# A change to a kernel

A Trainium2 kernel in raw Bass. Each change is traced through the code before it is run; then its result is given, and at the end why.

## The inputs

From the reference program:

~~~python
D_MODEL = 2048
BATCH = 1
SEQ = 256
DEPTH = 1
HEAD_DIM = 64
N_HEADS_SWA = 16
N_KV_SWA = 2
N_HEADS_FOX = 16
WINDOW = 128
BLOCK = 128
D_FF = 5632
CONV_WIDTH = 3
EPS = 1e-6
D_SWA = N_HEADS_SWA * HEAD_DIM
D_KV_SWA = N_KV_SWA * HEAD_DIM
D_FOX = N_HEADS_FOX * HEAD_DIM
D_MIX = D_SWA + D_FOX
D_IN = D_SWA + 2 * D_KV_SWA + 3 * D_FOX + N_HEADS_FOX
CTX_LEN = 256
GRID_W = 64
N_Q_HEADS = D_MODEL // (2 * HEAD_DIM)
N_KV_HEADS = N_Q_HEADS // 4
ATTN_WIDTH = N_Q_HEADS * HEAD_DIM
KV_WIDTH = N_KV_HEADS * HEAD_DIM
POOL_WINDOWS = (2, 4, 8, 16)
POOL_GROUPS = len(POOL_WINDOWS)
POOL_WIDTH = D_MODEL - ATTN_WIDTH
POOL_GROUP_DIM = POOL_WIDTH // POOL_GROUPS
MIX_WIDTH = ATTN_WIDTH + POOL_WIDTH
IN_WIDTH = ATTN_WIDTH + 2 * KV_WIDTH + POOL_WIDTH
D_FF_2 = 4 * D_MODEL
ROPE_BASE = 10000.0
N_MOD = 6
NEG_INF = -1e30
_drawn_inputs = setup_inputs
def setup_inputs(seed=0):
    out = dict(first_inputs(seed))
    for name, value in second_inputs(seed + 1).items():
        if name != "x":
            out[name + "_2"] = value
    return out
def setup_inputs(seed=0):
    import zlib
    import numpy as np
    out = dict(_drawn_inputs(seed))
    spreads = {}
    factors = {'conv_b': 3.515,
     'ctx_2': 6.005,
     'norm_attn_w_2': 8.0,
     'norm_mlp_w_2': 8.0,
     'b_ada_2': 2.928,
     'attn_sink_2': 8.0,
     'pool_scale_2': 4.858,
     'final_norm_w_2': 2.91}
    for name, (base, spread) in spreads.items():
        noise = np.random.default_rng([zlib.crc32(name.encode()), seed]).standard_normal(out[name].shape)
        drawn = base * np.exp(spread * noise) if base else spread * noise
        out[name] = __import__('jax').numpy.asarray(drawn.astype(out[name].dtype))
    for name, factor in factors.items():
        out[name] = (out[name] * factor).astype(out[name].dtype)
    return out
~~~

## The kernel

This version passes the check below. Parts that the changes do not touch are left out, as marked.

~~~python
from contextlib import ExitStack
import numpy as np
import concourse.bass as bass
from concourse import mybir
F32 = mybir.dt.float32
F32R = mybir.dt.float32r
ALU = mybir.AluOpType
ACT = mybir.ActivationFunctionType
AX_X = mybir.AxisListType.X
P = 128
TOK = 256
NB = TOK // P
D = 2048
KT = D // P
DH = 64
SCALE = DH ** -0.5
EPS = 1e-6
# ... lines 18 to 20 left out
STEPK = 2
# ... lines 22 to 25 left out
GV = N // 2
# ... lines 27 to 53 left out
FIRST_LOAD, FIRST_EVAC = {}, {}
_l = _e = 0
for _name, _n, _per in PHASES:
    FIRST_LOAD[_name], FIRST_EVAC[_name] = _l, _e
# ... lines 58 to 62 left out
def constants():
# ... lines 64 to 76 left out
    for b in range(NB):
        q = b * P + p
        t[:, C_MASK + b * N:C_MASK + b * N + TOK] = np.where(np.abs(q - c) <= 128, 0.0, NEG)
        for rc, pos in enumerate((q // 64, q % 64)):
            ang = (pos.astype(np.float32) * freq[None, :]).astype(np.float32)
            for half in range(2):
                at = b * DH + rc * 32 + half * 16
# ... lines 84 to 88 left out
        lo, hi = np.clip(q - w // 2, 0, TOK), np.clip(q - w // 2 + w, 0, TOK)
        pool[:, g, :] = ((s >= lo) & (s < hi)) / (hi - lo).astype(np.float32) - (s == q)
    return t, np.ascontiguousarray(pool.reshape(NB, P, len(WINDOWS) * TOK).transpose(1, 0, 2))
def build(nc, a):
    ctx = ExitStack()
    base = (nc.sbuf_base + 63) // 64 * 64
    top = [base]
    at = {}
    def region(name, size):
        at[name] = top[0]
        top[0] += size
    KB_ = 1024
# ... lines 101 to 124 left out
    h_hi = place("h_hi", [P, KT, TOK], "h", dt=F32R)
    h_lo = place("h_lo", [P, KT, TOK], "h", 16 * KB_, F32R)
# ... lines 127 to 175 left out
    gains = small("gains", [P, 120])
# ... lines 177 to 179 left out
    adac = small("adac", [P, 8, KT])
    silu = small("silu", [P, 2, KT])
    comb = small("comb", [P, KT])
# ... lines 183 to 185 left out
    ssq = small("ssq", [P, 8])
    xx = small("xx", [P, NB])
    dots = small("dots", [P, 2, NB, 4])
    sums = small("sums", [P, 4])
    unused = small("unused", [P, 1])
    rstd = small("rstd", [P, 4])
    rstdx = small("rstdx", [P, NB])
    rstdc = small("rstdc", [P, NB])
    sq = small("sq", [P, NB, 4])
# ... lines 195 to 208 left out
    T = ctx.enter_context(nc.psum_tensor("T", [P, 4, N], F32))
    def sem(name):
        return ctx.enter_context(nc.semaphore(name))
# ... lines 212 to 215 left out
    hi_ready, lo_ready, step_done = sem("hi_ready"), sem("lo_ready"), sem("step_done")
    bank_evac = sem("bank_evac")
# ... lines 218 to 226 left out
    squared, mean_ready, root_ready, rstd_ready = sem("squared"), sem("mean_ready"), sem("root_ready"), sem("rstd_ready")
    xn_act, xn_dve, prep_turned, tmp_act, tmp_dve, prep_hi, h_ready = (
        sem("xn_act"), sem("xn_dve"), sem("prep_turned"), sem("tmp_act"), sem("tmp_dve"), sem("prep_hi"), sem("h_ready"))
    x_new, crossed, block_done = sem("x_new"), sem("crossed"), sem("block_done")
# ... lines 231 to 246 left out
    ada_rows = nc.dram_tensor("ada_rows", (1, D), F32, kind="Internal").ap()
# ... lines 248 to 252 left out
    w_up2, w_down2 = tiles(a["w_mlp_up_2"][0]), tiles(a["w_mlp_down_2"][0])
    w_ada = tiles(a["w_ada_2"][0])
    def tokens(t):
        return t[0].rearrange("(b p) n -> p b n", p=P)
# ... lines 257 to 266 stand in the diff
        return T[:, q % 4, :]
    def split_tmp(q):
        return conv[:, 2 * (q % 2):2 * (q % 2) + 2, :].rearrange("p a b -> p (a b)")
    def pair_of(t, q):
        return t[:, 2 * q:2 * q + 2, :].rearrange("p a b -> p (a b)")
    def twice(src, n):
        return src.rearrange("p (g d) -> p g d", d=DH).unsqueeze(2).broadcast_to([P, n, 2, DH])
# ... lines 274 to 282 left out
    NARROW = 7
    def qk1(t, n=1):
        return qk1a[:, t:t + n, :] if t < 12 else qk1b[:, t - 12:t - 12 + n, :]
    def tt(pair):
        return T[:, 2 * pair:2 * pair + 2, :].rearrange("p a (j n) -> p (a j) n", n=TOK)
    block = ctx.enter_context(nc.Block())
    @block.sync
    def _(sp):
        def x_piece(g):
            sp.dma_start(x[:, :, g * N:g * N + N], tokens(a["x"])[:, :, g * N:g * N + N]).then_inc(x_in[g], 16)
        def load(l, src, d=0):
            for half in range(2):
# ... lines 295 to 297 left out
                for k in range(2):
                    if len(src.shape) == 4:
                        dst, part = raw[:, s % 8, :, GV * k:GV * k + GV], src[:, STEPK * half:STEPK * half + STEPK, k, :]
                    else:
                        dst, part = raw[:, s % 8, k, 0:src.shape[2]], src[:, STEPK * half + k, :]
                    sp.dma_start(dst, part).then_inc(raw_full[s % 8], 16)
# ... lines 304 to 350 left out
        for b in range(NB):
            for half in range(2):
                cols = slice(half * 1024, half * 1024 + 1024)
# ... lines 354 to 358 left out
    def _(pool):
        rows = [a["c_2"][0], a["c_ctx_2"], a["pre_mix_g"][0], a["grp_swa_g"][0], a["grp_fox_g"][0], a["pre_ffn_g"][0],
# ... lines 361 to 395 left out
        def load_row(src):
            pool.dma_start(row[:], src.broadcast_to([P, D])).then_inc(row_full, 16)
        pool.dma_start(tab1[:], a["table"][:, C_TRI:C_MASK]).then_inc(tab1_in, 16)
        ada(0)
        pool.wait_ge(step_done, 2 * FIRST_LOAD["out1"] - 3)
        pool.memset(vx1[:, :, :, DH:PV], 1.0).then_inc(v_ones, 1)
        pool.wait_ge(bank_evac, FIRST_EVAC["out1"])
# ... lines 403 to 407 left out
        pool.wait_ge(squared, SQUARED["out1b"])
        load_row(a["post_mix_g"])
        pool.wait_ge(prep_turned, PREP["out1"] + UNITS)
# ... lines 411 to 422 left out
        pool.wait_ge(h_ready, PREP["in2"] + UNITS)
        pool.dma_start(tab2[:], a["table"][:, C_MASK:C_END]).then_inc(tab2_in, 16)
        pool.wait_ge(bank_evac, FIRST_EVAC["in2"] + 6)
        pool.memset(vx2[:], 1.0).then_inc(v_ones, 1)
        pool.wait_ge(bank_evac, FIRST_EVAC["out2"])
# ... lines 428 to 433 left out
        pool.dma_start(final_row[:], a["final_norm_w_2"].rearrange("(a n) -> a n", a=1).broadcast_to([P, D])).then_inc(final_in, 16)
        pool.memset(ada_acc5[:], 0.0).then_inc(y_zero, 1)
        pool.wait_ge(bank_evac, FIRST_EVAC["mlp2"])
        load_row(a["b_ada_2"][:, 5 * D:6 * D])
        pool.wait_ge(prep_turned, PREP["up2"] + UNITS)
# ... lines 439 to 441 left out
    def _(act):
# ... lines 443 to 445 left out
        def square(src, total, out=junk):
            if taken[0]:
                act.wait_ge(squared, taken[0])
            act.activation(out[:], src, ACT.Square, accum_out=total).then_inc(squared, 1)
            taken[0] += 1
        def squares(g, src, out=junk, sums=sq):
# ... lines 452 to 459 stand in the diff
            def scale(q):
                cols = slice(q * UCOLS, q * UCOLS + UCOLS)
                act.activation(dst[:, 0, cols], src[:, 0, cols], ACT.Copy, scale=r(q)).then_inc(xn_act, 1)
            return scale
# ... lines 464 to 478 stand in the diff
                k = 2 * q + j
                ins = act.activation(split_tmp(q)[:, TOK * j:TOK * j + TOK], bank(q)[:, TOK * j:TOK * j + TOK], ACT.Identity,
# ... lines 481 to 487 stand in the diff
                act.wait_ge(step_done, s - 3 + d)
            act.activation(w_hi[:, s % 4, :, 0:width], raw[:, s % 8, :, 0:width],
                           ACT.Copy).then_inc(hi_ready, 1)
        def his(s, n, d=0):
# ... lines 492 to 502 left out
        def evac(dst, parity, func=ACT.Copy, width=N, s=None, d=0, scaled=False):
            act.wait_ge(step_done, s + d)
            for b in range(NB):
                scale = rstdx[:, b:b + 1] if scaled else 1.0
                act.activation(dst(b), G[:, 2 * parity + b, 0:width], func, scale=scale).then_inc(bank_evac, 1)
# ... lines 508 to 510 left out
        s0 = 2 * FIRST_LOAD["in1"]
# ... lines 512 to 522 left out
        act.activation(silu[:].rearrange("p a b -> p (a b)"), gains[:, 0:32], ACT.Exp, scale=-1.0).then_inc(silu_e, 1)
# ... lines 524 to 539 left out
        s0 = 2 * FIRST_LOAD["in1"]
        def in1_evac(n):
            width = W_IN1 - 8 * N if n == NARROW else N
# ... lines 543 to 556 left out
        act.wait_ge(rstd_ready, STAT["in1"] + 1)
# ... lines 558 to 585 left out
        def exps1(j):
            for i in range(2):
                n = 2 * j + i
                act.wait_ge(masked, n + 1)
                act.activation(sm1[:, n % 4, 0:P], sm1[:, n % 4, 0:P], ACT.Exp, scale=-1.0,
                               bias=nm[:, j % 4, 2 * i:2 * i + 1])
                act.activation(sm1[:, n % 4, P:3 * P], sm1[:, n % 4, P:3 * P], ACT.Exp, scale=-1.0,
                               bias=nm[:, j % 4, 2 * i + 1:2 * i + 2]).then_inc(p_ready, 1)
# ... lines 594 to 600 left out
        for j in range(HEADS):
# ... lines 602 to 604 left out
            act.activation(pt1[:, 2 * j % 4, :], T[:, 0, 0:3 * P], ACT.Copy).then_inc(pt_act, 1)
# ... lines 606 to 613 left out
        s0 = 2 * FIRST_LOAD["out1"]
        scale = scale_rows(o1, o1, lambda q: rstd[:, q // 4 * NB:q // 4 * NB + 1])
        root("out1a")
        act.wait_ge(rstd_ready, STAT["out1a"] + 1)
# ... lines 618 to 623 left out
        root("out1b", NB)
        act.wait_ge(rstd_ready, STAT["out1b"] + 1)
# ... lines 626 to 628 left out
        high("out1", 4, gains[:, GRP:], h_hi)
        high("out1", 5, gains[:, GRP:], h_hi)
        hi(s0 + 4)
        high("out1", 6, gains[:, GRP:], h_hi)
        high("out1", 7, gains[:, GRP:], h_hi)
        hi(s0 + 5)
        for c in range(4):
            if c == 0:
                his(s0 + 6, 5)
            else:
                body(s0 + 8 * c, n=7 if c == 3 else 8)
            if c < 3:
                act.wait_ge(step_done, s0 + 8 * c + 8)
# ... lines 642 to 650 stand in the diff
                squares(g, lambda b: x[:, b, g * N:g * N + N])
            return take
        def begin(s, high, scale=lambda q: None):
            scale(0)
            scale(1)
            high(0)
            scale(2)
            high(1)
            scale(3)
            high(2)
            scale(4)
            hi(s + 2)
            scale(5)
            high(3)
            high(4)
            scale(6)
            scale(7)
            hi(s + 3)
            high(5)
            hi(s + 4)
            high(6)
            hi(s + 5)
            high(7)
            hi(s + 6)
            hi(s + 7)
# ... lines 676 to 694 left out
        def y_squares(c):
            act.wait_ge(bank_evac, FIRST_EVAC["down1c"] + 2 * c + 2)
# ... lines 697 to 766 left out
        scale = scale_rows(x, y, lambda q: rstdx[:, 0:1])
# ... lines 768 to 772 left out
        s0 = 2 * FIRST_LOAD["in2"]
# ... lines 774 to 826 left out
        def turned_qk(g):
            act.wait_ge(qk_turned, 7 + g + 1)
            dst = q2t[:, 4 * g:4 * g + 2, :] if g < 2 else k2t[:, 2 * (g - 2), :].rearrange("p (a n) -> p a n", a=2)
            act.activation(dst, tt((7 + g) % 2)[:, 0:2, :], ACT.Copy).then_inc(qk_act, 1)
# ... lines 831 to 833 left out
        for k, col in enumerate((0, N, K2, U2, U2 + N), 1):
# ... lines 835 to 837 left out
            if k == 3:
                act.wait_ge(bank_evac, FIRST_EVAC["in2"] + 8)
# ... lines 840 to 850 left out
        def exps2(j):
            for i in range(2):
                u = 2 * j + i
                act.wait_ge(masked, 32 + u + 1)
                act.activation(sm2[:, u % 4, :], sm2[:, u % 4, :], ACT.Exp, scale=-1.0,
                               bias=nm[:, j // 2 % 4, 2 * i + j % 2:2 * i + j % 2 + 1]).then_inc(p_ready, 1)
# ... lines 857 to 861 left out
        for j in range(HEADS):
            for i in range(2):
# ... lines 864 to 867 left out
                act.activation(pt2[:, u % 4, :], T[:, i, :], ACT.Copy).then_inc(pt_act, 1)
            if j + 2 < HEADS:
                exps2(j + 2)
        for g in range(4):
            act.wait_ge(pooled_mm, g + 1)
            act.activation(pooled[:, 2 * g:2 * g + 2, :], G[:, g, :].rearrange("p (a n) -> p a n", a=2),
                           ACT.Copy).then_inc(pooled_ev, 1)
        s0 = 2 * FIRST_LOAD["out2"]
        for q in range(4):
            high("out2", q, None, a_hi)
        for q in range(4, UNITS):
            hi(s0 + q - 1)
            high("out2", q, gains[:, POOL_S:], a_hi, 8)
# ... lines 881 to 884 left out
                if c == 3:
                    sqrt_table()
                body(s0 + 8 * c, n=7 if c == 3 else 8)
                new_squares("out2")(c - 1)
# ... lines 889 to 895 stand in the diff
            def square():
                act.wait_ge(turned, u + 1 + du)
                act.wait_ge(a_ready, u + du)
                act.activation(conv[:], tt(0), ACT.Square).then_inc(up_read, 1)
            return square, lambda: None
        def group2(s, u, d, du, begun=False, last=False):
# ... lines 902 to 907 left out
            for c in range(4):
                body(s + 32 + 8 * c, d, None if c else post2(u + 3, du))
                if last and c:
                    new_squares("final")(c - 1)
        group2(s0, u0, 0, 0, begun=True)
        with act.Fori(0, GROUPS2 - 2) as g:
            group2(s0 + 64, u0 + 4, g * 64, g * 4)
        group2(s0 + 64 * (GROUPS2 - 1), u0 + 4 * (GROUPS2 - 1), 0, 0, last=True)
# ... lines 916 to 923 stand in the diff
    @block.vector
    def _(dve):
        chain = [0]
        def link(ins):
            chain[0] += 1
            ins.then_inc(vchain, 1)
            dve.wait_ge(vchain, chain[0])
        def lo(s, d=0, width=N):
# ... lines 932 to 934 left out
            dve.tensor_tensor(w_lo[:, s % 4, :, 0:width], raw[:, s % 8, :, 0:width],
                              w_hi[:, s % 4, :, 0:width].bitcast(F32), ALU.subtract).then_inc(lo_ready, 1)
# ... lines 937 to 939 left out
        def ada_op(run, k, d=0, dt=0):
# ... lines 941 to 945 left out
            for c, acc in enumerate(accs(q)):
                if first + k < 2 and run != ADA_LAST:
                    ins = dve.tensor_scalar(acc[:, half, :], ada_w[:, half, :], silu[:, c, 0:1], None, ALU.mult)
                else:
                    ins = dve.scalar_tensor_tensor(out=acc[:, half, :], in0=ada_tiles(run)[:, half, :],
# ... lines 951 to 953 left out
        def first_fold(f):
            c, half = f // 2, f % 2
            col = adac[:, 6 * c, 8 * half:8 * half + 8]
            dve.wait_ge(ada_summed, f + 1)
            dve.tensor_reduce(col, first_banks(f).rearrange("p a (t n) -> p (a t) n", n=P), AX_X, ALU.add).then_inc(first_read, 1)
            if half:
                dve.wait_ge(first_read, f + 1)
                link(dve.tensor_tensor(adac[:, 6 * c, :], adac[:, 6 * c, :], bada[:, 0:KT], ALU.add))
# ... lines 962 to 964 left out
        def ada_fold(v, half):
            q, c = ADA_SUMS[v]
            part = ADA_ORDER[q][0]
            col = adac[:, part + 6 * c, 8 * half:8 * half + 8]
            dve.wait_ge(ada_turned, 2 * v + half + 1)
            dve.tensor_reduce(col, T[:, 2:4, :].rearrange("p a (t n) -> p (a t) n", n=P), AX_X, ALU.add).then_inc(ada_folded, 1)
            if half:
                dve.wait_ge(ada_folded, 2 * v + 2)
# ... lines 973 to 1010 stand in the diff
        dve.tensor_copy(premix[:], G[:, 3, 0:KT]).then_inc(pre_ready, 1)
        dve.wait_ge(pre_ready, 1)
        s0 = 2 * FIRST_LOAD["in1"]
        def first_low(q):
            low("in1", q, premix, h_hi, h_lo)
        def silu_columns():
# ... lines 1017 to 1019 left out
            link(dve.tensor_scalar(flat, flat, 1.0, None, ALU.add))
            link(dve.reciprocal(flat, flat))
            link(dve.tensor_tensor(flat, flat, gains[:, 0:32], ALU.mult))
        def in1_tile(k):
            half = k % 2
            dve.wait_ge(ada_full[half], 16 * (k // 2 + 1))
            for c in range(2):
                ins = dve.scalar_tensor_tensor(out=ada_acc[:, c, half, :], in0=ada_w[:, half, :],
                                               scalar=silu[:, c, k // 2:k // 2 + 1],
                                               in1=ada_acc[:, c, half, :], op0=ALU.mult, op1=ALU.add)
# ... lines 1030 to 1036 left out
        dve.tensor_copy(gains[:], G[:, 3, P:P + 120]).then_inc(cols_ready, 1)
# ... lines 1038 to 1062 left out
        def forget():
            dve.wait_ge(bank_evac, 2 * NARROW + 2)
            for b in range(NB):
                ins = dve.tensor_tensor(ct8[:, b, :], p1[:, b, FB:FB + HEADS], bforget[:], ALU.add)
# ... lines 1067 to 1070 left out
        def forget_exp():
            dve.wait_ge(e_ready, 1)
            dve.tensor_scalar(lf[:], lf[:], 1.0, None, ALU.add).then_inc(e1_ready, 1)
        def forget_log():
            dve.wait_ge(l_ready, 1)
            dve.tensor_tensor(lf48[:, :, 0:HEADS], ct8[:], lf[:], ALU.subtract)
            dve.tensor_tensor(lf48[:, :, 32:48], ct8[:], lf[:], ALU.subtract).then_inc(lf_ready, 1)
        def forget_rows():
            dve.wait_ge(c_done, 1)
            dve.wait_ge(step_done, s0 + 70)
# ... lines 1081 to 1084 left out
            for c0, n in ((0, P), (P, TOK)):
                ins = dve.scalar_tensor_tensor(out=cT[32:48, c0:c0 + n], in0=T[32:48, 3, 0:n], scalar=-1 / SCALE,
# ... lines 1087 to 1112 left out
        def outputs(j, used, exped, dst):
# ... lines 1114 to 1122 left out
            dve.tensor_tensor(dst.rearrange("p k (i d) -> p k i d", d=DH),
                              out[:, :, 0:DH].rearrange("p (i k) d -> p k i d", k=NB),
                              r.rearrange("p (i k) -> p k i", k=NB).unsqueeze(3).broadcast_to([P, NB, 2, DH]),
                              ALU.mult).then_inc(o_evac, 1)
# ... lines 1127 to 1161 left out
        scale = scale_rows(o1, o1, lambda q, b: rstd[:, q // 4 * NB + b:q // 4 * NB + b + 1])
# ... lines 1163 to 1167 left out
        s0 = 2 * FIRST_LOAD["out1"]
# ... lines 1169 to 1175 left out
        low("out1", 4, gains[:, GRP:], h_hi, h_lo)
        low("out1", 5, gains[:, GRP:], h_hi, h_lo)
        lo(s0 + 4)
        low("out1", 6, gains[:, GRP:], h_hi, h_lo)
        low("out1", 7, gains[:, GRP:], h_hi, h_lo)
        first_fold(3)
        lo(s0 + 5)
        def weighed(c, b):
            dve.tensor_tensor(y[:, b, c * N:c * N + N], G[:, 2 * (c % 2) + b, :], row[:, c * N:c * N + N],
                              ALU.mult).then_inc(bank_evac, 1)
        tile = 0
        for c in range(4):
            for k in range(3 if c == 0 else 0, 7 if c == 3 else 8):
                lo(s0 + 8 * c + 3 + k)
                if (k in (3, 5, 7) if c == 0 else k in (1, 3, 5) if c == 3 else k % 2):
                    ada_op(*((1, tile) if tile < 2 else (2, tile - 2)))
# ... lines 1192 to 1218 stand in the diff
            low(2)
            rows(5)
            lo(s + 2)
            rows(6)
            low(3)
            rows(7)
            low(4)
            lo(s + 3)
            low(5)
            lo(s + 4)
            low(6)
            lo(s + 5)
            low(7)
            lo(s + 6)
            lo(s + 7)
        begin(2 * FIRST_LOAD["up1a"], residual, lambda q: low("up1", q, gains[:, PRE_FFN:], h_hi, h_lo))
        TILE_AT = {1: (4,), 2: (1, 5), 3: (1, 4, 6), 4: (1, 3, 5, 7), 6: (0, 1, 3, 4, 6, 7)}
        def body(s, d=0, post=None, n=8, adas=(), k0=0, fold=()):
            at = {2: (5, 6), 4: (5, 5, 6, 7)}[len(adas)] if k0 else TILE_AT.get(len(adas), ())
            for k in range(k0, n):
                lo(s + 3 + k, d)
                for at_, v, half in fold:
                    if at_ == k:
# ... lines 1242 to 1244 left out
                for a, op in zip(at, adas):
                    if a == k:
                        ada_op(*op)
        def post1(u, tile, a_tile, du=0, dt=0):
            def taps():
                dve.wait_ge(base_ready, u + 1 + du)
                for tap in (1, 0):
                    k = 2 - tap
                    for j in range(CK):
                        t = (tile + j) if j < 2 else (CT1 + tile + j - 2)
                        ins = dve.scalar_tensor_tensor(out=conv[:, j, k:TOK], in0=tt(0)[:, j, 0:TOK - k],
                                                       scalar=convw[:, tap, bass.ds(t + dt, 1)], in1=conv[:, j, k:TOK],
                                                       op0=ALU.mult, op1=ALU.add)
# ... lines 1258 to 1261 left out
            def product():
                hi, lo_ = (t[:, bass.ds(a_tile + dt, 2), :] for t in (a_hi, a_lo))
                dve.wait_ge(gelu_done, u + 1 + du)
                dve.tensor_tensor(prod[:], conv[:, 0:2, :], conv[:, 2:4, :], ALU.mult).then_inc(conv_used, 1)
# ... lines 1266 to 1268 left out
                dve.tensor_tensor(lo_, prod[:], hi.bitcast(F32), ALU.subtract).then_inc(a_ready, 1)
            return taps, product
        def down_evac(c, e, d=0):
            dve.wait_ge(step_done, e + d)
            for b in range(NB):
                dve.tensor_tensor(y[:, b, c * N:c * N + N], y[:, b, c * N:c * N + N], G[:, 2 * (c % 2) + b, :],
                                  ALU.add).then_inc(bank_evac, 1)
        def times_row(c):
            if c == 0:
                dve.wait_ge(row_full, 32)
            dve.wait_ge(squared, SQUARED["up1"] + (2, 14, 18)[c])
            cols = slice(c * N, c * N + N)
            dve.tensor_tensor(y[:, :, cols], y[:, :, cols], row[:, cols].unsqueeze(1).broadcast_to([P, NB, N]),
                              ALU.mult).then_inc(crossed, 1)
# ... lines 1283 to 1363 left out
        def y2_root():
# ... lines 1365 to 1370 left out
            for more in (sums[:, NB:2 * NB], xx[:]):
                for b in range(NB):
                    ins = dve.scalar_tensor_tensor(out=sums[:, b:b + 1], in0=sums[:, b:b + 1], scalar=r[:, b:b + 1],
# ... lines 1374 to 1387 left out
        s0 = 2 * FIRST_LOAD["in2"]
# ... lines 1389 to 1443 left out
        def rotate(b, first, heads, done, between):
            cols = slice(DH * first, DH * (first + heads))
# ... lines 1446 to 1448 left out
            for s in range(2):
                ins = dve.tensor_tensor(rot5[:, :, :, s, :], qk5[:, :, :, 1 - s, :],
# ... lines 1451 to 1455 left out
            dve.tensor_tensor(qk, qk, rot[:, 0:heads, :], ALU.add).then_inc(rope_done, 1)
            dve.wait_ge(rope_done, done)
        def turned_qk(g):
            dve.wait_ge(qk_turned, 7 + g + 1)
            dst = q2t[:, 4 * g + 2:4 * g + 4, :] if g < 2 else k2t[:, 2 * (g - 2) + 1, :].rearrange("p (a n) -> p a n", a=2)
            dve.tensor_copy(dst, tt((7 + g) % 2)[:, 2:4, :]).then_inc(qk_dve, 1)
        los(s0 + 19, 17)
        dve.wait_ge(bank_evac, FIRST_EVAC["in2"] + 8)
# ... lines 1464 to 1500 left out
        s0 = 2 * FIRST_LOAD["out2"]
        for q in range(4):
            low("out2", q, None, a_hi, a_lo)
        for q in range(4, UNITS):
            lo(s0 + q - 1)
            low("out2", q, gains[:, POOL_S:], a_hi, a_lo, 8)
        for c in range(4):
# ... lines 1508 to 1512 left out
            cols = slice(c * N, c * N + N)
            if c < 3:
                dve.wait_ge(step_done, s0 + 8 * c + 8)
                for b in range(NB):
                    weighed(c, b)
                dve.wait_ge(bank_evac, FIRST_EVAC["out2"] + 2 * c + 2)
# ... lines 1519 to 1524 stand in the diff
                    else:
                        dve.wait_ge(step_done, s0 + 32)
# ... lines 1527 to 1535 stand in the diff
                dve.tensor_copy(a_hi[:, 4 * c:4 * c + 4, :], conv[:]).then_inc(a_first, 1)
                dve.wait_ge(a_first, u + 1 + du)
                dve.tensor_tensor(a_lo[:, 4 * c:4 * c + 4, :], conv[:], a_hi[:, 4 * c:4 * c + 4, :].bitcast(F32),
                                  ALU.subtract).then_inc(a_ready, 1)
            return lambda: None, split
        def group2(s, u, d, du, first=0, dk=0, dt=0, begun=False, last=False):
            for c in range(4):
                body(s + 8 * c, d, post2(u + c - 1, c - 1, du) if c else None,
                     adas=[(ADA_LAST, first + 2 * c + k, dk, dt) for k in range(2)], k0=5 if begun and c == 0 else 0)
            if begun:
                dve.wait_ge(y_zero, 2)
            for c in range(4):
# ... lines 1548 to 1550 left out
                cols = slice(c * N, c * N + N)
                if not last:
                    down_evac(c, s + 32 + 8 * c + 8, d)
                elif c < 3:
                    down_evac(c, s + 32 + 8 * c + 8, d)
                    dve.wait_ge(bank_evac, FIRST_EVAC["mlp2"] + 16 * GROUPS2 - 8 + 2 * c + 2)
# ... lines 1557 to 1560 left out
        def gated(c):
            cols = slice(c * N, c * N + N)
            link(dve.tensor_tensor(y[:, :, cols], y[:, :, cols], row[:, cols].unsqueeze(1).broadcast_to([P, NB, N]), ALU.mult))
            ins = dve.tensor_tensor(x[:, :, cols], x[:, :, cols], y[:, :, cols], ALU.add)
            if c < 3:
                ins.then_inc(x_new, 1)
                dve.wait_ge(x_new, X_NEW["final"] + c + 1)
            else:
                link(ins)
        def weighed_out(cols, blocks):
            n = blocks.stop - blocks.start
            if cols.start == 0:
                dve.wait_ge(final_in, 16)
            dve.tensor_tensor(y[:, blocks, cols], x[:, blocks, cols],
                              final_row[:, cols].unsqueeze(1).broadcast_to([P, n, N]), ALU.mult)
        def g_row(half):
            dve.wait_ge(row_full, 64)
            dve.wait_ge(row_summed, half + 1)
            for c in (2 * half, 2 * half + 1):
                ins = dve.tensor_tensor(row[:, c * N:c * N + N], row[:, c * N:c * N + N], T[:, 2 + c % 2, :], ALU.add)
            ins.then_inc(row_added, 1)
            dve.wait_ge(row_added, half + 1)
        s0, u0 = 2 * FIRST_LOAD["mlp2"], UP0["mlp2"]
        dve.wait_ge(y_zero, 1)
        group2(s0, u0, 0, 0, begun=True)
# ... lines 1586 to 1591 stand in the diff
                dve.wait_ge(block_done, 4)
            else:
                dve.wait_ge(step_done, STEPS)
            weighed(3, b)
            dve.wait_ge(bank_evac, FIRST_EVAC["mlp2"] + 16 * GROUPS2 - 1 + b)
# ... lines 1597 to 1603 stand in the diff
    @block.tensor
    def _(pe):
        def step(s, parity, acts, kt, first, last, ready=None, d=0, width=N):
            pe.wait_ge(hi_ready, s + 1 + d)
            pe.wait_ge(lo_ready, s + 1 + d)
            if ready is not None:
                pe.wait_ge(*ready)
            for j in range(STEPK):
                wh, wl = w_hi[:, s % 4, j, 0:width], w_lo[:, s % 4, j, 0:width]
                for n, (hi, lo) in enumerate(acts):
                    for b in range(NB):
                        out = G[:, 2 * (parity if n == 0 else 1) + b, 0:width]
# ... lines 1616 to 1620 left out
            mm.then_inc(step_done, 1)
        def steps(s, k0, k1, parity, acts, ready, e=None, d=0, de=0, per=8, width=N, fold=()):
            if k0 == 0 and e is not None and not (isinstance(e, int) and e <= 0):
                pe.wait_ge(bank_evac, e + de)
# ... lines 1625 to 1632 left out
        def turn(name, src, q):
            if name in NORMED:
                if name != "up2":
                    pe.wait_ge(xn_act, NORMED[name] + q + 1)
                pe.wait_ge(xn_dve, NORMED[name] + q + 1)
            if name == "up1":
                pe.wait_ge(x_new, X_NEW[name] + q + 1)
            if name == "in1" and q % 2 == 0:
                pe.wait_ge(x_in[q // 2], 16)
            if q >= 4:
                pe.wait_ge(h_ready, PREP[name] + q - 3)
# ... lines 1644 to 1648 left out
        def turns(name, src, first=0, last=UNITS):
            for q in range(first, last):
                turn(name, src, q)
        def begin(name, src, s, parity, ready):
            turns(name, src, 0, 3)
            steps(s, 0, 1, parity, H, ready)
            turns(name, src, 3, 5)
            steps(s, 1, 2, parity, H, ready)
            turns(name, src, 5, 7)
            steps(s, 2, 3, parity, H, ready)
            turns(name, src, 7, 8)
# ... lines 1660 to 1712 left out
        s0, r = 2 * FIRST_LOAD["in1"], prepped("in1")
# ... lines 1714 to 1721 left out
        def turn1_qk(g):
# ... lines 1723 to 1729 left out
            for j, col in enumerate(QK[4 * g:4 * g + 4]):
                for b in range(NB):
                    src = p1[:, b, col:col + P] if col >= 0 else dup1[:, b, -1 - col].rearrange("p a d -> p (a d)")
# ... lines 1733 to 1746 left out
        def scores1(j):
# ... lines 1748 to 1757 left out
            for blk, (c0, w) in enumerate(((0, P), (P, 2 * P))):
                for i in range(2):
# ... lines 1760 to 1762 left out
                    rows = slice(DH * i, DH * i + DH)
# ... lines 1764 to 1836 left out
        s0, e0, r = 2 * FIRST_LOAD["out1"], FIRST_EVAC["out1"], prepped("out1")
# ... lines 1838 to 1887 left out
        s0, e0, r = 2 * FIRST_LOAD["in2"], FIRST_EVAC["in2"], prepped("in2")
# ... lines 1889 to 1891 left out
            steps(s0, k, k + 1, 0, H, prepped("ctx"), e0 - 2)
# ... lines 1893 to 1934 left out
        def turn_qk(g):
# ... lines 1936 to 1938 left out
            for j in range(4):
                for b in range(NB):
                    out = tt((7 + g) % 2)[:, j, b * P:b * P + P]
                    if g < 2:
                        src = p2[:, b, Q2 + P * (4 * g + j):Q2 + P * (4 * g + j + 1)]
                    else:
                        kv = 2 * (g - 2) + j // 2
                        src = dup2[:, NB * (j % 2) + b, kv].rearrange("p a d -> p (a d)")
# ... lines 1947 to 1961 left out
        def scores2(j):
# ... lines 1963 to 1967 left out
            for i in range(2):
                rows = slice(DH * i, DH * i + DH)
# ... lines 1970 to 2010 left out
        s0, e0, r = 2 * FIRST_LOAD["out2"], FIRST_EVAC["out2"], prepped("out2")
# ... lines 2012 to 2028 left out
        s0, e0, u0, r = 2 * FIRST_LOAD["mlp2"], FIRST_EVAC["mlp2"], UP0["mlp2"], prepped("up2")
# ... lines 2030 to 2055 left out
        group2(s0, e0, u0, begun=3)
# ... lines 2057 to 2078 left out
~~~

## The check

Each version is built for the chip and then run in the instruction-level simulator with its race detector on. The run must end, and the outputs must be finite and agree with the reference within bounds. A version can fail by a data race, a semaphore race, a deadlock, NaN or inf, wrong values, a read of memory that it has not written, or a refusal by the build. The simulator fills memory that was never written with NaN and refuses most reads of bytes that still belong to an earlier tile.

## Change 1, to the kernel above

~~~diff
--- before.py
+++ after.py
@@ -257,10 +257,11 @@
     C_C, C_CTX, PRE_MIX, GRP, PRE_FFN, NORM_A, NORM_M, POOL_S = [16 * i for i in range(8)]
     PREP = {"in1": 0, "out1": 8, "up1": 16, "ctx": 24, "in2": 32, "out2": 40, "up2": 48}
     NORMED = {"out1": 0, "ctx": 8, "in2": 16, "up2": 24}
-    SHIFTED = {"ctx": 0, "in2": 8, "up2": 16}
+    SHIFTED = {"ctx": 0, "in2": 8, "up2": 15}
     X_NEW = {"up1": 0, "in2": 8, "out2": 16, "final": 21}
-    STAT = {"in1": 0, "out1a": 1, "out1b": 2, "y1": 3, "up1": 4, "ctx": 5, "y2": 6, "in2": 7, "up2": 8, "final_0": 9, "final_1": 10}
-    SQUARED = {"in1": 8, "out1a": 12, "out1b": 16, "y1": 24, "up1": 32, "ctx": 44, "y2": 55, "in2": 56, "up2": 64, "final_0": 71, "final_1": 72}
+    STAT = {"in1": 0, "out1a": 1, "out1b": 2, "y1": 3, "up1": 5, "ctx": 6, "y2": 7, "in2": 8, "up2": 9, "final": 11}
+    MEAN = {"in1": 0, "out1a": 1, "out1b": 2, "y1": 3, "up1": 4, "ctx": 5, "y2": 6, "in2": 7, "up2": 8, "final": 9}
+    SQUARED = {"in1": 8, "out1a": 12, "out1b": 16, "y1": 24, "up1": 32, "ctx": 44, "y2": 55, "in2": 56, "up2": 64, "final": 72}
     UNITS = 8
     UCOLS = 2 * P
     def bank(q):
@@ -452,8 +453,13 @@
             for b in range(NB):
                 square(src(b), sums[:, b, g:g + 1], out)
         def root(name, at=0, n=NB):
-            act.wait_ge(mean_ready, STAT[name] + 1)
+            act.wait_ge(mean_ready, MEAN[name] + 1)
             act.activation(ssq[:, 4 + at:4 + at + n], ssq[:, at:at + n], ACT.Sqrt).then_inc(root_ready, 1)
+        def block_root(name, b):
+            act.wait_ge(mean_ready, MEAN[name] + 1)
+            act.wait_ge(squared, SQUARED[name] - 1 + b)
+            act.activation(ssq[:, 4 + b:5 + b], sq[:, b, 3:4], ACT.Sqrt, scale=1.0 / D,
+                           bias=ssq[:, b:b + 1]).then_inc(root_ready, 1)
         def sqrt_table():
             act.activation(unused[:], ones_col[:], ACT.Sqrt)
         def scale_rows(src, dst, r):
@@ -464,15 +470,19 @@
         def high(name, q, gain, hi, k0=0):
             act.wait_ge(prep_turned, PREP[name] + q + 1)
             if gain is None:
-                ins = act.activation(pair_of(hi, q), bank(q), ACT.Copy)
+                act.activation(pair_of(hi, q), bank(q), ACT.Copy).then_inc(prep_hi, 2)
             else:
                 for j in range(2):
                     k = 2 * q + j
-                    ins = act.activation(hi[:, k, :], bank(q)[:, TOK * j:TOK * j + TOK], ACT.Copy,
-                                         scale=gain[:, k - k0:k - k0 + 1])
-            ins.then_inc(prep_hi, 1)
+                    act.activation(hi[:, k, :], bank(q)[:, TOK * j:TOK * j + TOK], ACT.Copy,
+                                   scale=gain[:, k - k0:k - k0 + 1]).then_inc(prep_hi, 1)
         def high_shifted(name, q, gain, shift, hi):
             act.wait_ge(prep_turned, PREP[name] + q + 1)
+            if name == "up2" and q == 0:
+                for k in range(2):
+                    act.activation(hi[:, k, :], bank(q)[:, TOK * k:TOK * k + TOK], ACT.Identity,
+                                   scale=gain[:, k:k + 1], bias=shift[:, k:k + 1]).then_inc(prep_hi, 1)
+                return
             if q >= 2 or name == "in2":
                 act.wait_ge(h_ready, PREP[name] + q - 1)
             for j in range(2):
@@ -481,7 +491,7 @@
                                      scale=gain[:, k:k + 1], bias=shift[:, k:k + 1])
             ins.then_inc(tmp_act, 1)
             act.wait_ge(tmp_act, SHIFTED[name] + q + 1)
-            act.activation(pair_of(hi, q), split_tmp(q), ACT.Copy).then_inc(prep_hi, 1)
+            act.activation(pair_of(hi, q), split_tmp(q), ACT.Copy).then_inc(prep_hi, 2)
         def hi(s, d=0, width=N):
             act.wait_ge(raw_full[s % 8], 32 * (s // 8 + 1) + d * 4)
             if s >= 4:
@@ -642,9 +652,10 @@
                 squares(c, lambda b: G[:, 2 * (c % 2) + b, :])
         act.wait_ge(block_done, 1)
         square(G[:, 2, :], sq[:, 0, 3:4])
+        block_root("y1", 0)
         act.wait_ge(step_done, s0 + 32)
         square(G[:, 3, :], sq[:, 1, 3:4])
-        root("y1")
+        block_root("y1", 1)
         def new_squares(name):
             def take(g):
                 act.wait_ge(x_new, X_NEW[name] + g + 1 if name != "up1" else X_NEW[name] + 2 * g + 2)
@@ -889,7 +900,7 @@
         for b in range(NB):
             act.wait_ge(x_new, X_NEW["out2"] + 3 + b + 1)
             square(x[:, b, 3 * N:4 * N], sq[:, b, 3:4])
-        root("up2")
+            block_root("up2", b)
         begin(2 * FIRST_LOAD["mlp2"], lambda q: high_shifted("up2", q, comb, adac[:, 3, :], h_hi))
         s0, u0 = 2 * FIRST_LOAD["mlp2"], UP0["mlp2"]
         def post2(u, du):
@@ -916,8 +927,8 @@
         for b in range(NB):
             act.wait_ge(x_new, X_NEW["final"] + 3 + b + 1)
             square(x[:, b, 3 * N:4 * N], sq[:, b, 3:4])
-            root(f"final_{b}", b, 1)
-            act.wait_ge(rstd_ready, STAT[f"final_{b}"] + 1)
+            block_root("final", b)
+            act.wait_ge(rstd_ready, STAT["final"] + b + 1)
             for c in (1, 3):
                 act.activation(y[:, b, c * N:c * N + N], y[:, b, c * N:c * N + N], ACT.Copy,
                                scale=rstdx[:, b:b + 1]).then_inc(out_act, 1)
@@ -973,38 +984,47 @@
                 link(dve.tensor_tensor(adac[:, part + 6 * c, :], adac[:, part + 6 * c, :], bada[:, KT * part:KT * part + KT], ALU.add))
                 dve.memset(ones_again[:], 1.0).then_inc(ada_col, 1)
                 dve.wait_ge(ada_col, v + 2)
-        def root(name, dst, width=D, at=0, parts=slice(0, 4), keep=None, sums=sq, meanwhile=None, blocks=slice(0, NB)):
-            k, n = STAT[name], blocks.stop - blocks.start
-            cols = slice(at, at + n)
+        def root(name, dst, width=D, at=0, parts=slice(0, 4), keep=None, sums=sq, meanwhile=None):
+            k = STAT[name]
+            cols = slice(at, at + NB)
             dve.wait_ge(squared, SQUARED[name])
             raw_sums = ssq[:, cols] if keep is None else keep
-            link(dve.tensor_reduce(raw_sums, sums[:, blocks, parts], AX_X, ALU.add))
+            link(dve.tensor_reduce(raw_sums, sums[:, :, parts], AX_X, ALU.add))
             dve.tensor_scalar(ssq[:, cols], raw_sums, 1.0 / width, EPS, ALU.mult, ALU.add).then_inc(mean_ready, 1)
             if meanwhile is not None:
                 meanwhile()
             dve.wait_ge(root_ready, k + 1)
-            dve.reciprocal(dst, ssq[:, 4 + at:4 + at + n]).then_inc(rstd_ready, 1)
+            dve.reciprocal(dst, ssq[:, 4 + at:4 + at + NB]).then_inc(rstd_ready, 1)
             dve.wait_ge(rstd_ready, k + 1)
+        def partial_means(name):
+            dve.wait_ge(squared, SQUARED[name] - 2)
+            link(dve.tensor_reduce(ssq[:, 0:NB], sq[:, :, 0:3], AX_X, ALU.add))
+            dve.tensor_scalar(ssq[:, 0:NB], ssq[:, 0:NB], 1.0 / D, EPS, ALU.mult, ALU.add).then_inc(mean_ready, 1)
+        def block_recip(name, b, dst):
+            dve.wait_ge(root_ready, STAT[name] + b + 1)
+            dve.reciprocal(dst[:, b:b + 1], ssq[:, 4 + b:5 + b]).then_inc(rstd_ready, 1)
+            dve.wait_ge(rstd_ready, STAT[name] + b + 1)
         def scale_rows(src, dst, r, blocks=(1,)):
-            def scale(q):
+            def scale(q, blocks=blocks):
                 cols = slice(q * UCOLS, q * UCOLS + UCOLS)
                 for b in blocks:
                     ins = dve.tensor_scalar(dst[:, b, cols], src[:, b, cols], r(q, b), None, ALU.mult)
                 ins.then_inc(xn_dve, 1)
             return scale
         def low(name, q, gain, hi, lo_out, k0=0):
-            dve.wait_ge(prep_hi, PREP[name] + q + 1)
             if gain is None:
+                dve.wait_ge(prep_hi, 2 * (PREP[name] + q) + 2)
                 ins = dve.tensor_tensor(pair_of(lo_out, q), bank(q), pair_of(hi, q).bitcast(F32), ALU.subtract)
             else:
                 for j in range(2):
                     k = 2 * q + j
+                    dve.wait_ge(prep_hi, 2 * (PREP[name] + q) + j + 1)
                     ins = dve.scalar_tensor_tensor(out=lo_out[:, k, :], in0=bank(q)[:, TOK * j:TOK * j + TOK],
                                                    scalar=gain[:, k - k0:k - k0 + 1], in1=hi[:, k, :].bitcast(F32),
                                                    op0=ALU.mult, op1=ALU.subtract)
             ins.then_inc(h_ready, 1)
         def low_shifted(name, q, hi, lo_out):
-            dve.wait_ge(prep_hi, PREP[name] + q + 1)
+            dve.wait_ge(prep_hi, 2 * (PREP[name] + q) + 2)
             dve.tensor_tensor(pair_of(lo_out, q), split_tmp(q), pair_of(hi, q).bitcast(F32), ALU.subtract).then_inc(h_ready, 1)
         dve.memset(ones_col[:], 1.0)
         dve.wait_ge(pre_turned, 1)
@@ -1192,27 +1212,37 @@
                     tile += 1
             if c == 0:
                 dve.wait_ge(row_full, 16)
+            if c == 3:
+                partial_means("y1")
             if c < 3:
                 dve.wait_ge(squared, SQUARED["out1b"] + 2 * c + 2)
                 for b in range(NB):
                     weighed(c, b)
-        dve.wait_ge(squared, SQUARED["y1"] - 1)
+        def residual_block(q, b, z=None):
+            cols = slice(q * UCOLS, q * UCOLS + UCOLS)
+            return dve.scalar_tensor_tensor(out=x[:, b, cols], in0=y[:, b, cols] if z is None else z(b),
+                                            scalar=rstd[:, b:b + 1], in1=x[:, b, cols], op0=ALU.mult, op1=ALU.add)
+        def residual(q, z=None):
+            if z is not None or q >= 3:
+                residual_block(q, 0, z)
+            residual_block(q, 1, z).then_inc(x_new, 1)
+        dve.wait_ge(block_done, 1)
         weighed(3, 0)
         dve.wait_ge(x_again, 16)
-        root("y1", rstd[:, 0:NB], meanwhile=lambda: weighed(3, 1))
+        block_recip("y1", 0, rstd)
+        dve.wait_ge(bank_evac, FIRST_EVAC["up1a"] - 1)
+        for q in range(3):
+            residual_block(q, 0)
+        dve.wait_ge(step_done, s0 + 32)
+        weighed(3, 1)
+        block_recip("y1", 1, rstd)
         dve.wait_ge(bank_evac, FIRST_EVAC["up1a"])
-        def residual(q, z=None):
-            cols = slice(q * UCOLS, q * UCOLS + UCOLS)
-            for b in range(NB):
-                src = y[:, b, cols] if z is None else z(b)
-                ins = dve.scalar_tensor_tensor(out=x[:, b, cols], in0=src, scalar=rstd[:, b:b + 1], in1=x[:, b, cols],
-                                               op0=ALU.mult, op1=ALU.add)
-            ins.then_inc(x_new, 1)
-        def begin(s, rows, low):
-            rows(0)
-            rows(1)
-            rows(2)
+        def begin(s, rows, low, ahead=3):
+            for q in range(ahead):
+                rows(q)
             low(0)
+            for q in range(ahead, 3):
+                rows(q)
             rows(3)
             low(1)
             rows(4)
@@ -1519,6 +1549,7 @@
                 dve.tensor_tensor(x[:, :, cols], x[:, :, cols], y[:, :, cols], ALU.add).then_inc(x_new, 1)
             else:
                 combine(comb, NORM_M, 4)
+                partial_means("up2")
                 for b in range(NB):
                     if b == 0:
                         dve.wait_ge(block_done, 3)
@@ -1527,9 +1558,24 @@
                     weighed(c, b)
                     dve.wait_ge(bank_evac, FIRST_EVAC["out2"] + 6 + b + 1)
                     dve.tensor_tensor(x[:, b, cols], x[:, b, cols], y[:, b, cols], ALU.add).then_inc(x_new, 1)
-        root("up2", rstdx[:])
-        begin(2 * FIRST_LOAD["mlp2"], scale_rows(x, y, lambda q, b: rstdx[:, b:b + 1], (0, 1)),
-              lambda q: low_shifted("up2", q, h_hi, h_lo))
+        def normed(q, blocks):
+            cols = slice(q * UCOLS, q * UCOLS + UCOLS)
+            for b in blocks:
+                ins = dve.tensor_scalar(y[:, b, cols], x[:, b, cols], rstdx[:, b:b + 1], None, ALU.mult)
+            return ins
+        def first_low():
+            for k in range(2):
+                dve.wait_ge(prep_hi, 2 * PREP["up2"] + k + 1)
+                ins = dve.tensor_scalar(split_tmp(0)[:, TOK * k:TOK * k + TOK], bank(0)[:, TOK * k:TOK * k + TOK],
+                                        comb[:, k:k + 1], adac[:, 3, k:k + 1], ALU.mult, ALU.add)
+                link(ins)
+            dve.tensor_tensor(pair_of(h_lo, 0), split_tmp(0), pair_of(h_hi, 0).bitcast(F32), ALU.subtract).then_inc(h_ready, 1)
+        block_recip("up2", 0, rstdx)
+        for q in range(2):
+            normed(q, (0,))
+        block_recip("up2", 1, rstdx)
+        begin(2 * FIRST_LOAD["mlp2"], lambda q: normed(q, (1,) if q < 2 else (0, 1)).then_inc(xn_dve, 1),
+              lambda q: low_shifted("up2", q, h_hi, h_lo) if q else first_low(), 2)
         def post2(u, c, du):
             def split():
                 dve.wait_ge(up_read, u + 1 + du)
@@ -1586,6 +1632,7 @@
         with dve.Fori(0, GROUPS2 - 2) as g:
             group2(s0 + 64, u0 + 4, g * 64, g * 4, 8, g * 8, g * 4)
         group2(s0 + 64 * (GROUPS2 - 1), u0 + 4 * (GROUPS2 - 1), 0, 0, 8 * (GROUPS2 - 1), last=True)
+        partial_means("final")
         for b in range(NB):
             cols = slice(3 * N, 4 * N)
             if b == 0:
@@ -1597,7 +1644,7 @@
             dve.tensor_tensor(x[:, b, cols], x[:, b, cols], y[:, b, cols], ALU.add).then_inc(x_new, 1)
             dve.wait_ge(x_new, X_NEW["final"] + 3 + b + 1)
             weighed_out(cols, slice(b, b + 1))
-            root(f"final_{b}", rstdx[:, b:b + 1], at=b, blocks=slice(b, b + 1))
+            block_recip("final", b, rstdx)
             for c in (0, 2):
                 dve.tensor_scalar(y[:, b, c * N:c * N + N], y[:, b, c * N:c * N + N], rstdx[:, b:b + 1], None,
                                   ALU.mult).then_inc(out_ready, 1)
~~~

### Trace

1. Hunks in order.
- Constants: `SHIFTED["up2"]` 16→15, new `STAT`/`MEAN`, and `SQUARED["final"]` 72.
- ACT `root` waits on `MEAN`. New `block_root` reads `sq[:, b, 3:4]` and `ssq[:, b]`, and writes `ssq[:, 4+b]`.
- `high`/`high_shifted`: `prep_hi` rises by 2 per unit. "up2" q=0 writes `h_hi` straight from PSUM bank T0.
- ACT callers for y1, up2 and final use `block_root`.
- DVE `root` loses `blocks`. `partial_means` and `block_recip` are added, and `low` waits per half.
- DVE y1 tail: `weighed(3, 0)` now follows `block_done`, and `residual` is split by block. `begin` takes `ahead`.
- DVE up2: `partial_means`, `normed`, and `first_low` on `conv`, T0 and `h_lo`.
- DVE final: `partial_means`, `block_recip`.

2. Do the statistic counts agree? In order in1, out1a, out1b, y1, up1, ctx, y2, in2, up2, final, `mean_ready` rises once each, so `MEAN` 0..9 fits. `root_ready` and `rstd_ready` rise once each except twice for y1, up2 and final. That gives totals of 3 before y1, 5 before up1, 6 before ctx, 7 before y2, 8 before in2, 9 before up2 and 11 before final. These are exactly the `STAT` values. The last wait is `STAT["final"] + 1 + 1` = 13, and 13 increments exist. The printed counts close.

3. `squared`. For y1, squares of c=0..2 bring 16 to 22, and `partial_means` waits 24-2 = 22. Then `square(G[:, 2, :], ...)` gives 23 and the next 24; `block_root` waits 24-1+b = 23, 24, so the same-engine read of the accumulator output is guarded. For up2 the numbers are 62, 63, 64, and for final 70, 71, 72. They close.

4. Arithmetic. `partial_means` makes (sum of three)/D + EPS. `block_root` computes sqrt(sq3/D + that bias), which is the old mean plus EPS under the root. Columns `ssq[:, 0:2]` are rewritten only after the earlier ACT read raised `root_ready`, on which DVE waited. `sq[:, :, 0:3]` is reduced under `link` before the later `x_new` releases new ACT squares. The values agree.

5. Can `block_root("y1", 0)` deadlock? It waits `mean_ready` 4. DVE raises that in `partial_means("y1")`, before its own `dve.wait_ge(block_done, 1)`, and needs only 22 squares, already issued by ACT. For up2, squares 61 and 62 follow ACT's c=3 body, whose matching `lo` work precedes `partial_means`. The final case needs `x_new` from `gated(2)`, issued in the last `group2`. No cycle appears.

6. `tmp_act`: 16 increments precede up2. q=0 returns without one, so q=1 makes the 17th and waits 15+1+1 = 17. q=7 waits 23 and makes the 23rd. This closes on `"up2": 15`.

7. `prep_hi`: units before "up2" number 48, so 96 increments. `first_low` waits 97 and 98; q=1 in `low_shifted` waits 2*49+2 = 100, matching one increment by 2. The overview in the Trainium skill says compute semaphores step by 1. The language's `then_inc` takes a count, and nothing printed shows a refusal of 2 on an ACTIVATE. This stays a small uncertainty for the build.

8. `first_low`: DVE writes `split_tmp(0)`, i.e. `conv[:, 0:2]`. ACT's next write there is q=2, after `h_ready >= PREP+1`, raised by the final subtraction. Each `tensor_scalar` is followed by `link(ins)`, so the subtraction's read is guarded. The scalars `comb` and `adac` are both fp32 [P, 1], legal together. One fused rounding on ACT against DVE's arithmetic is immaterial, since `h_lo` is taken from DVE's own full value. PE's q=4 overwrite of T0 waits `h_ready` PREP+1. Those dependencies close.

9. `normed`: q=0,1 of block 0 run after `block_recip("up2", 0, rstdx)`, which implies ACT saw `x_new` for block 0's last column group. Block 1 runs after `block_recip(..., 1, ...)`. For q<2 the increment of `xn_dve` sits on the block 1 instruction, after block 0. Then rows 0 and 1, `low(0)`, rows 2 and 3: PE can turn q=0 before `low(0)` needs it. No hang.

10. `residual`: blocks 0 of q=0..2 run once in the explicit loop after `bank_evac` up1a-1, `x_again` 16 and the reciprocal. `residual(q)` then adds only block 1 for q<3, and both blocks for q=3..7. No block is added twice. PE's overwrite of G2 is held behind `x_new`, which follows both roots and so both ACT squares.

11. Now the PSUM bank itself. Before, DVE did `dve.wait_ge(squared, SQUARED["y1"] - 1)` and then `weighed(3, 0)`, so ACT's `square(G[:, 2, :], sq[:, 0, 3:4])` had finished. After, DVE does `dve.wait_ge(block_done, 1)` and `weighed(3, 0)`, which reads `G[:, 2, :]`. ACT does `act.wait_ge(block_done, 1)` and `square(G[:, 2, :], ...)`. Both are released by the same increment and read all 512 columns of one bank on all 128 partitions. Does any wait lie between? DVE's next dependence on ACT is `block_recip("y1", 0, rstd)`, issued after `weighed`. ACT's only wait on DVE, `mean_ready` 4, comes after the square and was raised beforehand. Nothing orders the two.

12. Is read against read harmless? The Trainium skill's PSUM page says no: ScalarE read with VectorE read on one bank and quadrant raises `PSUM_COLLISION` and returns wrong data, disjoint columns included. The second block repeats it: DVE waits `step_done, s0 + 32` and reads G3 in `weighed(3, 1)`, while ACT waits the same value and squares G3.

13. The halved `low` opens the same hole earlier. ACT raises `prep_hi` after j=0 and goes on to `bank(q)[:, TOK:2*TOK]`. DVE, waiting only `2 * (PREP[name] + q) + j + 1`, starts on `bank(q)[:, 0:TOK]`. Both lie in bank T[q % 4]. The old single increment after both halves kept them apart. `first_low` has the same shape on T0. `turned_qk`, by contrast, gives ACT `[:, 0:2, :]` and DVE `[:, 2:4, :]`, two different banks.

14. Final: `block_recip("final", b, rstdx)` follows `weighed_out`, and ACT waits 12+b. The scaling of y keeps its order.

15. Weighing: counts, values and waits for progress close. What remains is unordered ACT and DVE reads of one PSUM bank, met first in the gained `low` during in1 and again, fully overlapped, at G2 and G3. The skill's PSUM rule makes this a bank conflict. The uncertainty is whether the simulator's detector counts two reads. The forecast is a bank conflict reported as a race.

Verdict before the run: it fails with a data race (chance of passing: 45 in 100).

### Result

The version failed with a data race.

~~~text
PsumBankConflict: PSUM bank conflict (core 0): DVE READ(T) and the earlier Activation READ(T) both use PSUM bank 4, partitions 0-31, and nothing orders them: the earlier instruction is Activation instruction #5 and engine DVE is only synchronized with Activation instructions through #4.
Prior Instruction I-2527 : ACT Activation out=[dt.float32r@h_hi_52_set+256:[[4096, 128], [1, 256]]] in=[dt.float32@T_set+256:[[2048, 128], [1, 256]], 0, dt.float32@premix_98_set+1:[[16, 128], [1, 1]], 0] func=ActivationFunctionType.Copy  update:S[prep_hi]++1
Current Instruction I-5979 : DVE TensorScalarPtr wait:S[prep_hi]>=1 out=[dt.float32r@h_lo_53_set:[[4096, 128], [1, 256]]] in=[dt.float32@T_set:[[2048, 128], [1, 256]], dt.float32@premix_98_set:[[16, 128], [1, 1]], dt.float32@h_hi_52_set:[[4096, 128], [1, 256]]] op0=AluOpType.mult reverse0=False op1=AluOpType.subtract reverse1=False apply_transpose=False is_tensor_scalar_addr=False is_scalar_tensor_tensor=True is_tensor_tensor_scan=False negate_second_output=False 
~~~

## Trying a fix

Step 13 found this: instruction I-5979 in `low` passes on `prep_hi` >= 1 while I-2527 still reads PSUM bank 4 for the second half. Both halves must be counted. `first_low` and the G2 and G3 reads of steps 11 and 12 need ACT's reads finished too.

~~~diff
--- before.py
+++ after.py
@@ -1019,5 +1019,5 @@
                 for j in range(2):
                     k = 2 * q + j
-                    dve.wait_ge(prep_hi, 2 * (PREP[name] + q) + j + 1)
+                    dve.wait_ge(prep_hi, 2 * (PREP[name] + q) + 2)
                     ins = dve.scalar_tensor_tensor(out=lo_out[:, k, :], in0=bank(q)[:, TOK * j:TOK * j + TOK],
                                                    scalar=gain[:, k - k0:k - k0 + 1], in1=hi[:, k, :].bitcast(F32),
@@ -1227,5 +1227,5 @@
                 residual_block(q, 0, z)
             residual_block(q, 1, z).then_inc(x_new, 1)
-        dve.wait_ge(block_done, 1)
+        dve.wait_ge(squared, SQUARED["y1"] - 1)
         weighed(3, 0)
         dve.wait_ge(x_again, 16)
@@ -1234,5 +1234,5 @@
         for q in range(3):
             residual_block(q, 0)
-        dve.wait_ge(step_done, s0 + 32)
+        dve.wait_ge(squared, SQUARED["y1"])
         weighed(3, 1)
         block_recip("y1", 1, rstd)
@@ -1566,5 +1566,5 @@
         def first_low():
             for k in range(2):
-                dve.wait_ge(prep_hi, 2 * PREP["up2"] + k + 1)
+                dve.wait_ge(prep_hi, 2 * PREP["up2"] + 2)
                 ins = dve.tensor_scalar(split_tmp(0)[:, TOK * k:TOK * k + TOK], bank(0)[:, TOK * k:TOK * k + TOK],
                                         comb[:, k:k + 1], adac[:, 3, k:k + 1], ALU.mult, ALU.add)
~~~

Each DVE read now follows ACT's last read of the same bank: `prep_hi` counts both halves, and `squared` 23 and 24 count the squares of G2 and G3. Those squares wait only on PE and earlier squares, so no cycle arises. The per-block roots and early rows stay. A second fault hidden behind the first, in left-out users of `conv` or `prep_hi`, is the remaining risk, and a modest one. Chance of passing: 82 in 100.

The patched version gave wrong values.

~~~text
output 0 (1, 256, 2048): relative error 3.594e-01 (under 2e-2 is asked for); farthest at (0, 39, 675): 0.5061513781547546 for 15.723307609558105
~~~

### A second try, on top of the first

The first fault is gone: no bank conflict is reported, and a wrong value it hid now shows. The farthest element, token 39 and column 675, lies in block 0 and in unit q=2 (512 to 767). The changed `residual` skips block 0 when `z is None` and `q < 3`, because the y1 tail adds those units beforehand. Step 10 counted only that use. A function that also takes `z` likely serves the second residual, after "y2", in left-out lines, where early columns would come from y without `z`; nothing adds block 0 there beforehand. The line `if z is not None or q >= 3:` then drops it. A repair has to restrict the skip to the "up1a" call and let every other call add both blocks.

~~~diff
--- before.py
+++ after.py
@@ -1223,8 +1223,8 @@
             return dve.scalar_tensor_tensor(out=x[:, b, cols], in0=y[:, b, cols] if z is None else z(b),
                                             scalar=rstd[:, b:b + 1], in1=x[:, b, cols], op0=ALU.mult, op1=ALU.add)
-        def residual(q, z=None):
-            if z is not None or q >= 3:
-                residual_block(q, 0, z)
-            residual_block(q, 1, z).then_inc(x_new, 1)
+        def residual(q, z=None, blocks=(0, 1)):
+            for b in blocks:
+                ins = residual_block(q, b, z)
+            ins.then_inc(x_new, 1)
         dve.wait_ge(squared, SQUARED["y1"] - 1)
         weighed(3, 0)
@@ -1262,5 +1262,6 @@
             lo(s + 6)
             lo(s + 7)
-        begin(2 * FIRST_LOAD["up1a"], residual, lambda q: low("up1", q, gains[:, PRE_FFN:], h_hi, h_lo))
+        begin(2 * FIRST_LOAD["up1a"], lambda q: residual(q, blocks=(1,) if q < 3 else (0, 1)),
+              lambda q: low("up1", q, gains[:, PRE_FFN:], h_hi, h_lo))
         TILE_AT = {1: (4,), 2: (1, 5), 3: (1, 4, 6), 4: (1, 3, 5, 7), 6: (0, 1, 3, 4, 6, 7)}
         def body(s, d=0, post=None, n=8, adas=(), k0=0, fold=()):
~~~

Block 0 of units 0 to 2 is still added exactly once, by the y1 tail ahead of the "up1a" call, and any later call adds both blocks as the kernel did before the change. Each call still raises `x_new` once, on the block 1 instruction, so no count moves. The later call rests on left-out lines, but block, unit and column all match it. A further numerical fault is possible and less likely. Chance of passing: 90 in 100.

The patched version passed the check.

The pass confirms both tries; the patched version was not run on a chip. That another `residual` call relied on block 0 was a guess at left-out lines, which the run bears out. The patch cures both faults and gives up the early half starts in `low` and `first_low` and the overlap of DVE's weighing with ACT's squares. The per-half increments in `high` now release nothing early. The `first_low`, G2 and G3 hunks were not tested alone. The first try's sentence that those squares wait only on PE and earlier squares is not exact: ACT's square of G3 stands behind `block_root("y1", 0)`, which waits for `mean_ready` from DVE. DVE raises it in `partial_means("y1")`, before its waits on `squared` 23 and 24, so there is still no cycle.

## Why change 1 failed

Two rules decide. The Trainium skill's PSUM page forbids two engines in one bank and quadrant at once, two reads included. Before the change, one increment after both halves, and the waits on `squared` around `weighed`, kept ACT and DVE apart. On the chip, overlapping reads raise `PSUM_COLLISION` and mostly return wrong data, so the change would go wrong on a chip whenever the reads overlap (not run).

The second rule is plain program meaning: work moved out of a shared function for one caller may be skipped for that caller alone. Before, `residual` looped over both blocks for every caller.

The trace in hindsight. The forecast of a data race was right, and step 13 decided it. The first run settles step 15's doubt, since the detector counts two reads, and step 7's, since the build accepted increments by 2. It did not reach the overlaps of steps 11 and 12 or `first_low`.

Step 15 is false where it says that values close: the next run, free of the conflict, gave wrong values. Step 10 followed `residual` through the "up1" use alone and did not ask who else calls it. Step 5 (`gated(2)` in the last `group2`) and step 10 (PE's overwrite of G2) rested partly on left-out lines.

To carry over. When a change splits one completion signal into halves, or replaces a wait on another engine's read by a wait on the common producer, check whether two of TensorE, ScalarE and VectorE can now access one PSUM bank and quadrant at once. Disjoint columns and read-only access do not excuse it. When a change makes a shared function skip work done beforehand, check that it was done beforehand for every call that skips it.
